# Strided layouts for the stationary activation tiles, and interleaved weight columns for the gate and output-projection groups

A Trainium2 kernel in Tile, reviewed for correctness before it was run.

## The reference

~~~python
import math
import jax, jax.numpy as jnp
from jax import lax
import numpy as np
D_MODEL = 4096
BATCH = 1
SEQ = 256
DEPTH = 1
MIX_WIDTH = D_MODEL
ML_HEADS = 8
ML_DV = MIX_WIDTH // 2 // ML_HEADS
ML_DQK = ML_DV // 2
ML_WIDTH = ML_HEADS * ML_DV
ML_QK_WIDTH = ML_HEADS * ML_DQK
ML_CHUNK = 64
ML_CONV = 4
NSA_HEADS = 16
NSA_HD = (MIX_WIDTH - ML_WIDTH) // NSA_HEADS
NSA_GROUPS = 4
NSA_HPG = NSA_HEADS // NSA_GROUPS
NSA_WIDTH = NSA_HEADS * NSA_HD
NSA_KV_WIDTH = NSA_GROUPS * NSA_HD
CMP_STRIDE = 16
CMP_LEN = 2 * CMP_STRIDE
CMP_HIDDEN = 2 * NSA_HD
SEL_LEN = 64
SEL_TOPK = 16
SEL_QBLOCK = 64
WIN = 512
WIN_QBLOCK = 128
N_BRANCH = 3
REL_BUCKETS = 32
REL_MAX_DIST = 128
PLE_DIM = 256
EPS = 1e-6
NEG_INF = -1e30
FORCE_SCORE = 1e4
IN_SPLITS = (ML_QK_WIDTH, ML_QK_WIDTH, ML_WIDTH, ML_WIDTH, ML_WIDTH, ML_HEADS, ML_HEADS,
             NSA_WIDTH, NSA_KV_WIDTH, NSA_KV_WIDTH, NSA_KV_WIDTH, NSA_KV_WIDTH,
             NSA_KV_WIDTH, NSA_KV_WIDTH, NSA_HEADS * N_BRANCH, NSA_WIDTH)
IN_WIDTH = sum(IN_SPLITS)
kernel_name = 'hymba_mlstm_nsa_block'
def _split(u, widths):
    offs = np.cumsum(widths)[:-1].tolist()
    return jnp.split(u, offs, axis=-1)
def _rmsnorm(x, w):
    xf = x.astype(jnp.float32)
    y = xf * lax.rsqrt(jnp.mean(xf * xf, axis=-1, keepdims=True) + EPS)
    return (y * w.astype(jnp.float32)).astype(x.dtype)
def _causal_conv(x, w):
    K, S = w.shape[0], x.shape[1]
    xp = jnp.pad(x, ((0, 0), (K - 1, 0), (0, 0)))
    return sum(xp[:, j:j + S] * w[j] for j in range(K))
def _rel_bucket(dist):
    n = jnp.maximum(dist, 0)
    max_exact = REL_BUCKETS // 2
    nf = jnp.maximum(n, 1).astype(jnp.float32)
    large = max_exact + (jnp.log(nf / max_exact) / math.log(REL_MAX_DIST / max_exact)
                         * (REL_BUCKETS - max_exact)).astype(jnp.int32)
    large = jnp.minimum(large, REL_BUCKETS - 1)
    return jnp.where(n < max_exact, n, large)
def _masked_softmax(scores, mask):
    s = jnp.where(mask, scores, NEG_INF)
    return jnp.where(mask, jax.nn.softmax(s, axis=-1), 0.0)
def _mlstm(q, k, v, log_i, log_f):
    B, S, NH, _ = q.shape
    nc = S // ML_CHUNK
    def to_chunks(a):
        a = a.astype(jnp.float32).reshape((B, nc, ML_CHUNK) + a.shape[2:])
        return jnp.swapaxes(jnp.moveaxis(a, 1, 0), 2, 3)
    tril = jnp.tril(jnp.ones((ML_CHUNK, ML_CHUNK), dtype=bool))
    def step(carry, xs):
        C, n, m = carry
        qc, kc, vc, li, lf = xs
        b = jnp.cumsum(lf, axis=-1)
        D = jnp.where(tril, b[..., :, None] - b[..., None, :] + li[..., None, :], -jnp.inf)
        a = b + m[..., None]
        m_t = jnp.maximum(a, jnp.max(D, axis=-1))
        Dw = jnp.exp(D - m_t[..., None])
        inter = jnp.exp(a - m_t)
        sc = jnp.einsum('bhtd,bhsd->bhts', qc, kc) * Dw
        num = inter[..., None] * jnp.einsum('bhtd,bhdv->bhtv', qc, C) + jnp.einsum('bhts,bhsv->bhtv', sc, vc)
        den = inter * jnp.einsum('bhtd,bhd->bht', qc, n) + jnp.sum(sc, axis=-1)
        h = num / jnp.maximum(jnp.abs(den), jnp.exp(-m_t))[..., None]
        bL = b[..., -1]
        w = bL[..., None] - b + li
        m_new = jnp.maximum(bL + m, jnp.max(w, axis=-1))
        wk = jnp.exp(w - m_new[..., None])
        decay = jnp.exp(bL + m - m_new)
        C_new = decay[..., None, None] * C + jnp.einsum('bhs,bhsd,bhsv->bhdv', wk, kc, vc)
        n_new = decay[..., None] * n + jnp.einsum('bhs,bhsd->bhd', wk, kc)
        return (C_new, n_new, m_new), h
    init = (jnp.zeros((B, NH, ML_DQK, ML_DV), jnp.float32),
            jnp.zeros((B, NH, ML_DQK), jnp.float32),
            jnp.zeros((B, NH), jnp.float32))
    _, h = lax.scan(step, init, (to_chunks(q), to_chunks(k), to_chunks(v),
                                 to_chunks(log_i), to_chunks(log_f)))
    h = jnp.moveaxis(jnp.swapaxes(h, 2, 3), 0, 1)
    return h.reshape(B, S, NH, ML_DV)
def _compress(x, pe, w1, w2):
    B, S, G, hd = x.shape
    seg = x.reshape(B, S // CMP_STRIDE, CMP_STRIDE, G, hd)
    blk = jnp.concatenate([seg[:, :-1], seg[:, 1:]], axis=2) + pe[:, None, :]
    blk = jnp.moveaxis(blk, 2, 3).reshape(B, -1, G, CMP_LEN * hd)
    return jax.nn.silu(blk @ w1) @ w2
def _nsa(q, kc, vc, ks, vs, kwin, vwin, g, q_norm_w, k_norm_w,
         pe_k, pe_v, k_w1, k_w2, v_w1, v_w2, rel_bias):
    B, S = q.shape[:2]
    G, Hg, hd = NSA_GROUPS, NSA_HPG, NSA_HD
    scale = hd ** -0.5
    t = jnp.arange(S)
    qg = _rmsnorm(q.reshape(B, S, G, Hg, hd), q_norm_w)
    kcmp = _rmsnorm(_compress(kc.reshape(B, S, G, hd), pe_k, k_w1, k_w2), k_norm_w[0])
    vcmp = _compress(vc.reshape(B, S, G, hd), pe_v, v_w1, v_w2)
    n_cmp = S // CMP_STRIDE - 1
    cmp_start = jnp.arange(n_cmp) * CMP_STRIDE
    dist_c = t[:, None] - (cmp_start + CMP_LEN - 1)[None, :]
    bias_c = rel_bias[_rel_bucket(dist_c)].reshape(S, n_cmp, G, Hg).transpose(2, 3, 0, 1)
    sc = jnp.einsum('bsghd,bcgd->bghsc', qg, kcmp).astype(jnp.float32) * scale + bias_c.astype(jnp.float32)
    p_c = _masked_softmax(sc, dist_c >= 0)
    o_c = jnp.einsum('bghsc,bcgd->bsghd', p_c.astype(vcmp.dtype), vcmp)
    n_sel = S // SEL_LEN
    sel_start = jnp.arange(n_sel) * SEL_LEN
    overlap = ((cmp_start[:, None] < sel_start[None, :] + SEL_LEN)
               & (cmp_start[:, None] + CMP_LEN > sel_start[None, :])).astype(jnp.float32)
    imp = jnp.einsum('bghsc,cn->bgsn', p_c, overlap)
    cur = (t // SEL_LEN)[:, None]
    blk_i = jnp.arange(n_sel)[None, :]
    forced = (blk_i == 0) | (blk_i == cur) | (blk_i == cur - 1)
    imp = jnp.where(forced, FORCE_SCORE, imp)
    imp = jnp.where(blk_i > cur, NEG_INF, imp)
    k_top = min(SEL_TOPK, n_sel)
    _, idx = lax.top_k(imp, k_top)
    ks_b = _rmsnorm(ks.reshape(B, n_sel, SEL_LEN, G, hd), k_norm_w[1]).transpose(0, 3, 1, 2, 4)
    vs_b = vs.reshape(B, n_sel, SEL_LEN, G, hd).transpose(0, 3, 1, 2, 4)
    nqb = S // SEL_QBLOCK
    q_blocks = jnp.moveaxis(qg.reshape(B, nqb, SEL_QBLOCK, G, Hg, hd), 1, 0)
    idx_blocks = idx.reshape(B, G, nqb, SEL_QBLOCK, k_top).transpose(2, 0, 1, 3, 4)
    t_blocks = t.reshape(nqb, SEL_QBLOCK)
    tbl = rel_bias.reshape(REL_BUCKETS, G, Hg).transpose(1, 0, 2)
    bi = jnp.arange(B)[:, None, None, None]
    gi = jnp.arange(G)[None, :, None, None]
    n_keys = k_top * SEL_LEN
    def sel_block(args):
        qb, ib, tb = args
        kg = ks_b[bi, gi, ib].reshape(B, G, SEL_QBLOCK, n_keys, hd)
        vg = vs_b[bi, gi, ib].reshape(B, G, SEL_QBLOCK, n_keys, hd)
        pos = (ib[..., None] * SEL_LEN + jnp.arange(SEL_LEN)).reshape(B, G, SEL_QBLOCK, n_keys)
        dist = tb[:, None] - pos
        bias = jnp.moveaxis(tbl[gi, _rel_bucket(dist)], -1, 2)
        s = jnp.einsum('bqghd,bgqkd->bghqk', qb, kg).astype(jnp.float32) * scale + bias.astype(jnp.float32)
        pr = _masked_softmax(s, (dist >= 0)[:, :, None])
        return jnp.einsum('bghqk,bgqkd->bqghd', pr.astype(vg.dtype), vg)
    o_s = lax.map(sel_block, (q_blocks, idx_blocks, t_blocks))
    o_s = jnp.moveaxis(o_s, 0, 1).reshape(B, S, G, Hg, hd)
    nwb = S // WIN_QBLOCK
    n_back = WIN // WIN_QBLOCK
    def band(a):
        ap = jnp.pad(a, ((0, 0), (WIN, 0), (0, 0), (0, 0))).reshape(B, nwb + n_back, WIN_QBLOCK, G, hd)
        return jnp.concatenate([ap[:, j:j + nwb] for j in range(n_back + 1)], axis=2)
    kwb = band(_rmsnorm(kwin.reshape(B, S, G, hd), k_norm_w[2]))
    vwb = band(vwin.reshape(B, S, G, hd))
    qw = qg.reshape(B, nwb, WIN_QBLOCK, G, Hg, hd)
    kw_len = (n_back + 1) * WIN_QBLOCK
    qi = jnp.arange(WIN_QBLOCK)
    ki = jnp.arange(kw_len)
    dist_w = qi[:, None] + WIN - ki[None, :]
    k_abs = jnp.arange(nwb)[:, None, None] * WIN_QBLOCK - WIN + ki[None, None, :]
    mask_w = (dist_w >= 0) & (dist_w < WIN) & (k_abs >= 0)
    bias_w = rel_bias[_rel_bucket(dist_w)].reshape(WIN_QBLOCK, kw_len, G, Hg).transpose(2, 3, 0, 1)
    s = jnp.einsum('bnqghd,bnkgd->bnghqk', qw, kwb).astype(jnp.float32) * scale + bias_w.astype(jnp.float32)
    pr = _masked_softmax(s, mask_w[None, :, None, None])
    o_w = jnp.einsum('bnghqk,bnkgd->bnqghd', pr.astype(vwb.dtype), vwb).reshape(B, S, G, Hg, hd)
    gs = jax.nn.sigmoid(g.reshape(B, S, G, Hg, N_BRANCH))
    o = gs[..., 0:1] * o_c + gs[..., 1:2] * o_s + gs[..., 2:3] * o_w
    return o.reshape(B, S, NSA_WIDTH)
def setup_inputs(seed: int = 0) -> dict:
    key = jax.random.key(seed)
    ks = jax.random.split(key, 20)
    L = DEPTH
    def nrm(k, shape, s):
        return s * jax.random.normal(k, shape, jnp.float32)
    return {
        'x': nrm(ks[0], (BATCH, SEQ, D_MODEL), 1.0),
        'p': nrm(ks[1], (DEPTH, BATCH, SEQ, PLE_DIM), 1.0),
        'norm_w': 1.0 + nrm(ks[2], (L, D_MODEL), 0.05),
        'w_in': nrm(ks[3], (L, D_MODEL, IN_WIDTH), D_MODEL ** -0.5),
        'ml_conv_w': nrm(ks[4], (L, ML_CONV, 2 * ML_QK_WIDTH), ML_CONV ** -0.5),
        'ml_i_bias': nrm(ks[5], (L, ML_HEADS), 0.1),
        'ml_f_bias': 3.0 + nrm(ks[6], (L, ML_HEADS), 0.5),
        'ml_head_norm_w': 1.0 + nrm(ks[7], (L, ML_HEADS, ML_DV), 0.05),
        'nsa_q_norm_w': 1.0 + nrm(ks[8], (L, NSA_HD), 0.05),
        'nsa_k_norm_w': 1.0 + nrm(ks[9], (L, N_BRANCH, NSA_HD), 0.05),
        'cmp_pe_k': nrm(ks[10], (L, CMP_LEN, NSA_HD), 0.1),
        'cmp_pe_v': nrm(ks[11], (L, CMP_LEN, NSA_HD), 0.1),
        'cmp_k_w1': nrm(ks[12], (L, CMP_LEN * NSA_HD, CMP_HIDDEN), (CMP_LEN * NSA_HD) ** -0.5),
        'cmp_k_w2': nrm(ks[13], (L, CMP_HIDDEN, NSA_HD), CMP_HIDDEN ** -0.5),
        'cmp_v_w1': nrm(ks[14], (L, CMP_LEN * NSA_HD, CMP_HIDDEN), (CMP_LEN * NSA_HD) ** -0.5),
        'cmp_v_w2': nrm(ks[15], (L, CMP_HIDDEN, NSA_HD), CMP_HIDDEN ** -0.5),
        'rel_bias': nrm(ks[16], (REL_BUCKETS, NSA_HEADS), 0.5),
        'w_out': nrm(ks[17], (L, MIX_WIDTH, D_MODEL), MIX_WIDTH ** -0.5),
        'ple_proj': nrm(ks[18], (L, PLE_DIM, D_MODEL), PLE_DIM ** -0.5),
        'ple_gate': nrm(ks[19], (L, D_MODEL, D_MODEL), D_MODEL ** -0.5),
    }
def reference(x, p, norm_w, w_in, ml_conv_w, ml_i_bias, ml_f_bias, ml_head_norm_w,
              nsa_q_norm_w, nsa_k_norm_w, cmp_pe_k, cmp_pe_v, cmp_k_w1, cmp_k_w2,
              cmp_v_w1, cmp_v_w2, rel_bias, w_out, ple_proj, ple_gate):
    B, S, _ = x.shape
    for layer in range(DEPTH):
        h = _rmsnorm(x, norm_w[layer])
        u = h @ w_in[layer]
        (ml_q, ml_k, ml_v, ml_o, ml_z, ml_i, ml_f,
         ns_q, ns_kc, ns_vc, ns_ks, ns_vs, ns_kw, ns_vw, ns_g, ns_z) = _split(u, IN_SPLITS)
        qk = jax.nn.silu(_causal_conv(jnp.concatenate([ml_q, ml_k], axis=-1), ml_conv_w[layer]))
        mq, mk = jnp.split(qk, 2, axis=-1)
        mq = mq.reshape(B, S, ML_HEADS, ML_DQK)
        mk = mk.reshape(B, S, ML_HEADS, ML_DQK) * (ML_DQK ** -0.5)
        mv = ml_v.reshape(B, S, ML_HEADS, ML_DV)
        log_i = (ml_i + ml_i_bias[layer]).astype(jnp.float32)
        log_f = jax.nn.log_sigmoid((ml_f + ml_f_bias[layer]).astype(jnp.float32))
        hm = _rmsnorm(_mlstm(mq, mk, mv, log_i, log_f).astype(x.dtype), ml_head_norm_w[layer])
        y_ml = hm.reshape(B, S, ML_WIDTH) * jax.nn.sigmoid(ml_o) * jax.nn.silu(ml_z)
        y_ns = _nsa(ns_q, ns_kc, ns_vc, ns_ks, ns_vs, ns_kw, ns_vw, ns_g,
                    nsa_q_norm_w[layer], nsa_k_norm_w[layer], cmp_pe_k[layer], cmp_pe_v[layer],
                    cmp_k_w1[layer], cmp_k_w2[layer], cmp_v_w1[layer], cmp_v_w2[layer],
                    rel_bias) * jax.nn.silu(ns_z)
        x = x + jnp.concatenate([y_ml, y_ns], axis=-1) @ w_out[layer]
        x = x + jax.nn.sigmoid(x @ ple_gate[layer]) * (p[layer] @ ple_proj[layer])
    return x
_drawn_inputs = setup_inputs
def setup_inputs(seed=0):
    import zlib
    import numpy as np
    out = dict(_drawn_inputs(seed))
    spreads = {}
    factors = {'ml_i_bias': 64.0,
     'ml_head_norm_w': 5.669,
     'nsa_q_norm_w': 8.0,
     'nsa_k_norm_w': 8.0,
     'cmp_pe_k': 8.0,
     'cmp_pe_v': 5.381,
     'rel_bias': 6.063}
    for name, (base, spread) in spreads.items():
        noise = np.random.default_rng([zlib.crc32(name.encode()), seed]).standard_normal(out[name].shape)
        drawn = base * np.exp(spread * noise) if base else spread * noise
        out[name] = __import__('jax').numpy.asarray(drawn.astype(out[name].dtype))
    for name, factor in factors.items():
        out[name] = (out[name] * factor).astype(out[name].dtype)
    return out
~~~

## The kernel before

This version passed the check below.

Parts that the change does not touch are left out, as marked.

~~~python
from collections import deque
from contextlib import ExitStack
import numpy as np
import concourse.bass as bass
import concourse.tile as tile
from concourse import mybir
from concourse._compat import with_exitstack
from concourse.masks import make_identity
F32 = mybir.dt.float32
F32R = mybir.dt.float32r
AF = mybir.ActivationFunctionType
OP = mybir.AluOpType
AX = mybir.AxisListType
S = 256
D = 4096
EPS = 1e-6
NEG = -1e30
NCMP = 15
HD = 128
COLS = {"kc": 10256, "vc": 10768, "ks": 11280, "vs": 11792, "kw": 12304, "vw": 12816}
COLS.update({f"nq{i}": 8208 + 512 * i for i in range(4)})
COLS.update({f"mq{i}": 512 * i for i in range(2)})
COLS.update({f"mk{i}": 1024 + 512 * i for i in range(2)})
COLS.update({f"mv{i}": 2048 + 512 * i for i in range(4)})
GATES = [("nz", 0), ("nz", 1), ("mz", 0), ("mo", 0), ("mz", 1), ("mo", 1)]
GATE0 = {"nz": 13376, "mz": 6144, "mo": 4096}
PAIRS = [("kc", "vc"), ("ks", "kw"), ("vs", "vw"), ("mv0", "mv1"), ("mv2", "mv3")]
SINGLES = ["nq0", "nq1", "nq2", "nq3", "mq0", "mk0", "mq1", "mk1"]
P1, P2, P3, P4, P5 = range(-11, -6)
LOOK = 3
RAWB = 6
MIXED = (3, 5, 7, 9, 11, 13)
MORE = 1
def _plan(head, mixed, between, tail):
    p = [("C", k) for k in head]
    for m, k in zip(mixed, between):
        ms = m if isinstance(m, tuple) else (m,)
        p += [("a", x) for x in ms] + [("C", k)] + [("c", x) for x in ms]
    return p + [("C", k) for k in tail]
PROJ = [("p", 0), ("p", 1)]
FULL = _plan((0,), (3, 5, 7, (9, 11), 13, 1), (2, 4, 6, 8, 10, 12), (14, 15))
SHIFT = _plan((0,), MIXED, (1, 2, 4, 6, 8, 10), (12, 14, 15))
PLANS = {g: FULL for g in (-5, -4, -3, -2, 1, 2)}
# ... lines 44 to 51 left out
HOMES = {
# ... lines 53 to 66 left out
def hymba_block(ctx: ExitStack, tc: tile.TileContext, a, out: bass.AP):
    nc = tc.nc
    MM = nc.tensor.matmul
    cp = ctx.enter_context(tc.tile_pool(name="consts", bufs=1))
    sm_ = ctx.enter_context(tc.tile_pool(name="smalls", bufs=1))
    wk = ctx.enter_context(tc.tile_pool(name="work", bufs=1))
    psp = ctx.enter_context(tc.tile_pool(name="psum", bufs=1, space=bass.MemoryType.PSUM))
    drp = ctx.enter_context(tc.tile_pool(name="dram", bufs=1, space=bass.MemoryType.DRAM))
    ctx.enter_context(tc.manual_schedule())
    def bank(bset, i, shape):
        if bset:
            return side(i, shape)
        return psp.tile(shape, F32, tag=f"mm{i // 2}", name=f"mm{i // 2}", bufs=2)
    def side(i, shape):
        return psp.tile(shape, F32, tag=f"sd{i}", name=f"sd{i}")
    def utile(shape):
        return wk.tile(shape, F32, tag="u", name="u", bufs=3)
    def sqtile(shape):
        return wk.tile(shape, F32, tag="sq", name="sq")
    def stile(shape):
        return wk.tile(shape, F32, tag="s", name="s", bufs=3)
    def pttile(shape):
        return wk.tile(shape, F32, tag="pt", name="pt", bufs=2)
    def small(shape, tag, bufs=2):
        return sm_.tile(shape, F32, tag=tag, name=tag, bufs=bufs)
    def const(name, shape):
        t = cp.tile(shape, F32, name=name + "_c")
        nc.gpsimd.dma_start(t, a[name])
        return t
    sm_.tile([128, 16], F32, name="pad")
    nw = cp.tile([128, 32], F32, name="nw")
# ... lines 98 to 102 left out
    for _ in range(2):
        MM(wps, warm[:, 128:256], warm, start=True, stop=True)
    idn = cp.tile([128, 128], F32, name="idn")
    make_identity(nc, idn)
    epst = cp.tile([128, 1], F32, name="epst")
    nc.gpsimd.memset(epst, EPS)
    ones = cp.tile([8, 128], F32, name="ones")
    nc.gpsimd.memset(ones, 1.0)
    rel33 = cp.tile([33, 16], F32, name="rel33")
# ... lines 112 to 122 left out
    w2 = wk.tile([128, 4, 128], F32, tag="w2", name="w2")
    nc.gpsimd.dma_start(w2, a["w2"])
    rt = cp.tile([128, 2], F32, name="rt")
    cw = cp.tile([128, 3], F32, name="cw")
    biasc = cp.tile([128, 23, 16], F32, name="biasc")
    nc.gpsimd.memset(biasc[:, 15:23], NEG)
    gi = cp.tile([128, 2, 64], F32, name="gi")
    sg = cp.tile([128, 2, 48], F32, name="sg")
    kct = cp.tile([128, 4, NCMP], F32, name="kct")
    vcmp = wk.tile([128, 4, 128], F32, tag="vcmp", name="vcmp")
    mrow = cp.tile([8, 256], F32, name="mrow")
    gt = cp.tile([128, 3, 8], F32, name="gt")
    em = cp.tile([128, 2, 8], F32, name="em")
    hss = cp.tile([128, 2, 8], F32, name="hss")
    rr = cp.tile([128, 2, 8], F32, name="rr")
    mrow_d = drp.tile([8, 256], F32, name="mrow_d")
    rext_d = drp.tile([16, 384], F32, name="rext_d")
# ... lines 140 to 143 left out
    def step(queues=None):
        for queue in queues or (urgent, fifo):
            while queue:
# ... lines 147 to 149 left out
                except StopIteration:
                    queue.popleft()
        return False
    def step_dry():
        for g in list(dry):
            got = next(g, g)
            if got is g:
                dry.remove(g)
            elif got == "wait":
                continue
            return True
# ... lines 161 to 175 left out
    def t_rms():
        ssq = small([128, 2, 4], "ssq")
        def load(j):
            nat[j] = wk.tile([128, 2, 1024], F32, tag=f"nat{j % 2}", name=f"xn{j}")
# ... lines 180 to 200 left out
    def t_onehot():
        held["oh"] = wk.tile([33, 864], F32, tag="sq", name="oh")
# ... lines 203 to 231 left out
    def t_c2(us):
        for kv in range(2):
            u = us[1 - kv]
            ct = wk.tile([128, 4, 256], F32, tag="qt", name="ct", bufs=2)
# ... lines 236 to 243 left out
    def t_xp():
        while "ct" not in done:
            yield "wait"
        for q in range(4):
            if q % 2 == 0:
                both_q = wk.tile([128, 2, 8, 120], F32, tag=f"nat{q // 2}", name="xq")
# ... lines 250 to 329 left out
    def t_kk(us):
# ... lines 331 to 339 left out
        def norm(br):
            v = us[1 - br].rearrange("p t (h d) -> p (t h) d", d=128)
            nc.vector.reciprocal(ss[br], ss[br])
            nc.vector.tensor_tensor(v, v, ss[br][:, :, None].to_broadcast([128, 8, 128]), op=OP.mult)
        def keep(br, pp):
            kh, kl = held["kh"], held["kl"]
            c = cw[:, br + 1:br + 2]
# ... lines 347 to 366 left out
        for i, n in enumerate(("kh", "kl")):
            held[n] = wk.tile([128, 4, 2, 256], F32R, tag=f"nat{i}", name=n)
# ... lines 369 to 428 left out
    def t_nq(flag, g):
# ... lines 430 to 434 left out
        qh, ql = (wk.tile([128, 4, 256], F32R, tag="qt", name=n, bufs=2) for n in ("qh", "ql"))
# ... lines 436 to 442 left out
        def load_tb(h):
            tb[h] = wk.tile([128, 256], F32, tag="tb", name="tb", bufs=3)
# ... lines 445 to 537 left out
        def pv(i):
# ... lines 539 to 541 left out
            for b in range(2):
                for s in range(t + 1):
                    MM(o[t][:, h, :], ptb[i][:, b, s, :], v[:, s, b, g * 128:(g + 1) * 128],
                       start=(h == 0 and b == 0 and s == 0), stop=False)
            if h == 3:
                MM(o[t].rearrange("p h d -> p (h d)"), cm["pct"][:, t, :], cm["bd"].rearrange("p h d -> p (h d)"),
                   start=False, stop=True)
        def out_t(t):
            nc.scalar.activation(y[:, t, (g % 2) * 512:(g % 2) * 512 + 512], o[t].rearrange("p h d -> p (h d)"), AF.Copy)
# ... lines 551 to 554 left out
        for i in range(11):
# ... lines 556 to 563 left out
            if i < 8:
                behind.append(lambda i=i: (coef(i), scale(i)))
            if i == 9:
                if g % 2 == 0:
                    nat[2 + g // 2] = wk.tile([128, 2, 1024], F32, tag=f"nat{2 + g // 2}", name=f"y{2 + g // 2}")
# ... lines 569 to 574 left out
    def t_mqk(flag, k, j):
        yield
        u = held.pop(flag)
        pp = [transposed(u, 0), transposed(u, 1)]
        unread.remove(flag)
        c = utile([128, 4, 264])
        nc.gpsimd.memset(c[:, :, 0:3], 0.0)
        yield
        nc.scalar.activation(c[:, :, 3:131], pp[0], AF.Copy)
        nc.vector.tensor_copy(c[:, :, 131:259], pp[1])
        yield
        acc = sqtile([128, 4, 256])
# ... lines 587 to 593 left out
        r = wk.tile([128, 4, 256], F32, tag="qt", name="mqk", bufs=2)
# ... lines 595 to 597 left out
    def t_mlstm(j):
        q, k, v = held["m0"], held["m1"], held[f"mv{j}"]
        mbs = {}
        def load_m(hl):
            mbs[hl] = wk.tile([128, 2, 128], F32, tag="tb", name="mb", bufs=3)
# ... lines 603 to 606 left out
        y = nat[j] = wk.tile([128, 2, 1024], F32, tag=f"nat{j}", name=f"y{j}")
        yield
        st = [{} for _ in range(4)]
        def scores(hl):
            ps = st[hl]["ps"] = side(hl % 2, [128, 3, 128])
            MM(ps[:, 0:2, :].rearrange("p a b -> p (a b)"), k[:, hl, 0:128], q[:, hl, :], start=True, stop=True)
            MM(ps[:, 2, :], k[:, hl, 128:256], q[:, hl, 128:256], start=True, stop=True)
        def decay(hl):
            h, mb = 4 * j + hl, mbs.pop(hl)
            if hl + 2 < 4:
                load_m(hl + 2)
            w = st[hl]["w"] = stile([128, 3, 128])
            tm = st[hl]["tm"] = stile([128, 2, 128])
            nc.vector.tensor_tensor(tm, mb, future[:, None, :].to_broadcast([128, 2, 128]), op=OP.add)
            nc.scalar.activation(w[:, 1], mb[:, 1], AF.Exp, bias=gt[:, 1, h:h + 1], scale=-1.0)
        def decay2(hl):
            h, w, tm = 4 * j + hl, st[hl]["w"], st[hl]["tm"]
            nc.scalar.activation(w[:, 0], tm[:, 0], AF.Exp, bias=gt[:, 0, h:h + 1], scale=-1.0)
            nc.scalar.activation(w[:, 2], tm[:, 1], AF.Exp, bias=gt[:, 2, h:h + 1], scale=-1.0)
        def weigh(hl):
            sc = st[hl]["sc"] = pttile([128, 3, 128])
            nc.vector.scalar_tensor_tensor(sc, st[hl]["ps"], 128 ** -0.5, st[hl]["w"], op0=OP.mult, op1=OP.mult)
        def values(hl):
            sc = st[hl]["sc"]
            n = st[hl]["n"] = [side(2, [128, 257]), side(3, [128, 257])]
            MM(n[0], sc[:, 0], v[:, 0, hl, :], start=True, stop=True)
            MM(n[1], sc[:, 1], v[:, 0, hl, :], start=True, stop=False)
            MM(n[1], sc[:, 2], v[:, 1, hl, :], start=False, stop=True)
        def normal(hl):
            h, n = 4 * j + hl, st[hl]["n"]
            dn = small([128, 2], "dn")
            for t in range(2):
# ... lines 639 to 648 left out
        stages = (scores, decay, decay2, weigh, values, normal)
        for i in range(12):
            for hl in range(4):
                if 0 <= i - 2 * hl < 6:
                    stages[i - 2 * hl](hl)
            yield
        hs = slice(4 * j, 4 * j + 4)
        rsqrt(rr[:, :, hs], hss[:, :, hs], 256)
        done.add(f"ml{j}")
        yield
    sh, sl = [None] * 8, [None] * 8
    def new_stat(c):
        sh[c] = wk.tile([128, 4, 256], F32R, tag=f"sh{c}", name=f"sh{c}")
        sl[c] = wk.tile([128, 4, 256], F32R, tag=f"sl{c}", name=f"sl{c}")
    cb = {}
    def mixed_tiles(kp, which):
        tag, i = HOMES[which][kp]
        if tag == "pt":
            return [wk.tile([128, 4, 128], F32R, tag="pt", name="cb", bufs=2) for _ in range(2)]
        if i is None:
            t = wk.tile([128, 2, 4, 128], F32R, tag=tag, name="cb", **({"bufs": 2} if tag == "qt" else {}))
        else:
            if (which, tag) not in held:
                held[which, tag] = wk.tile([128, 2, 2, 4, 128], F32R, tag=tag, name="cb")
            t = held[which, tag][:, i]
        return t[:, 0], t[:, 1]
    def t_mix(kps, flag, after=None, gap=0):
        f = {}
        while after and after not in done:
            yield "wait"
        for i in range(len(kps) + 1):
            if i:
                nc.vector.tensor_sub(cb[flag, kps[i - 1]][1], f[i - 1], cb[flag, kps[i - 1]][0])
                done.add(f"{flag}{kps[i - 1] // 2}m")
            if i == len(kps):
                return
            c, b = kps[i] // 2, 2 * (kps[i] % 2)
            v = f[i] = stile([128, 4, 128])
            nc.vector.tensor_add(v.rearrange("p a t -> p (a t)"), sh[c][:, b:b + 2].rearrange("p k t -> p (k t)"),
                                 sl[c][:, b:b + 2].rearrange("p k t -> p (k t)"))
            for _ in range(1 + gap):
                yield
            nc.vector.tensor_sub(v[:, 3:0:-2], v[:, 1::-1], v[:, 3:0:-2])
            nc.vector.tensor_sub(v[:, 0], v[:, 0], v[:, 3])
            nc.vector.tensor_sub(v[:, 2], v[:, 2], v[:, 0])
            for _ in range(1 + gap):
                yield
            cb[flag, kps[i]] = mixed_tiles(kps[i], flag)
            nc.scalar.activation(cb[flag, kps[i]][0], v, AF.Copy)
            yield
    def t_stat(chunks, weighted, bset=1, pace=2, pause=0):
        def chunk(c, col0, gate, flag):
            src, o = nat[col0 // 1024], col0 % 1024
            scales = col0 // 128 in weighted
            pp = [bank(bset, 2 * (c % 2) + half, [128, 2, 256]) for half in range(2)]
            for i in range(4):
                for t in range(2):
                    k = o + i * 128
                    nc.tensor.transpose(pp[i // 2][:, i % 2, t * 128:(t + 1) * 128], src[:, t, k:k + 128], idn)
            yield
            new_stat(c)
            f = {}
            for half in range(2):
                p, hs = pp[half], slice(2 * half, 2 * half + 2)
                w = [hnw[:, col0 // 128 + 2 * half + i:col0 // 128 + 2 * half + i + 1] for i in range(2)] if scales else None
                if 2 * c + half in MIXED and c >= 4:
                    f[half] = stile([128, 4, 128])
                    if scales:
                        for i in range(2):
                            nc.scalar.activation(f[half][:, 2 * i:2 * i + 2].rearrange("p a t -> p (a t)"), p[:, i],
                                                 AF.Copy, scale=w[i])
                        nc.scalar.activation(sh[c][:, hs].rearrange("p k t -> p (k t)"),
                                             f[half].rearrange("p a t -> p (a t)"), AF.Copy)
                        continue
                    nc.scalar.activation(f[half].rearrange("p a t -> p (a t)"), p.rearrange("p a t -> p (a t)"), AF.Copy)
                if scales:
                    for i in range(2):
                        nc.scalar.activation(sh[c][:, 2 * half + i], p[:, i], AF.Copy, scale=w[i])
                else:
                    nc.scalar.activation(sh[c][:, hs], p, AF.Copy)
            yield
            for half in range(2):
                p, hs = pp[half], slice(2 * half, 2 * half + 2)
                if scales and half in f:
                    nc.vector.tensor_sub(sl[c][:, hs].rearrange("p k t -> p (k t)"),
                                         f[half].rearrange("p a t -> p (a t)"),
                                         sh[c][:, hs].rearrange("p k t -> p (k t)"))
                elif scales:
                    for i in range(2):
                        k = col0 // 128 + 2 * half + i
                        nc.vector.scalar_tensor_tensor(sl[c][:, 2 * half + i], p[:, i], hnw[:, k:k + 1],
                                                       sh[c][:, 2 * half + i], op0=OP.mult, op1=OP.subtract)
                else:
                    nc.vector.tensor_sub(sl[c][:, hs], p, sh[c][:, hs])
            done.add(flag)
            for v in f.values():
                nc.vector.tensor_sub(v[:, 3:0:-2], v[:, 1::-1], v[:, 3:0:-2])
                nc.vector.tensor_sub(v[:, 0], v[:, 0], v[:, 3])
                nc.vector.tensor_sub(v[:, 2], v[:, 2], v[:, 0])
            if not f:
                return
            yield
            for half, v in f.items():
                cb[flag[0], 2 * c + half] = mixed_tiles(2 * c + half, flag[0])
                nc.scalar.activation(cb[flag[0], 2 * c + half][0], v, AF.Copy)
            yield
            for half, v in f.items():
                nc.vector.tensor_sub(cb[flag[0], 2 * c + half][1], v, cb[flag[0], 2 * c + half][0])
            done.add(flag + "m")
        under_way, waiting = deque(), deque(chunks)
        while under_way or waiting:
            for _ in range(len(under_way)):
                g = under_way.popleft()
                if next(g, g) is not g:
                    under_way.append(g)
            if waiting and pause <= 0 and waiting[0][2] in done:
# ... lines 765 to 775 left out
    def wide_group(name, w, stat_flag, post, marks=None, after=None):
        flag = f"ev_{name}"
        box = {}
        prev = evq[-2] if len(evq) >= 2 else None
        evq.append(flag)
        def start():
            if prev:
                require(prev)
            box["ps"] = [bank(0, 2 - 2 * (SINGLES.index(name) % 2), [128, 512]) for _ in range(2)]
        for u in range(16):
            def mm(hi, lo, u=u):
                for j in range(2):
                    c, k = divmod(2 * u + j, 4)
                    first, last = (u == 0 and j == 0), (u == 15 and j == 1)
                    for s, m, st in ((sh, hi, first), (sl, hi, False)):
                        for t in range(2):
                            MM(box["ps"][t], s[c][:, k, t * 128:(t + 1) * 128], m[:, j, :], start=st, stop=False)
                    for t in range(2):
                        MM(box["ps"][t], sh[c][:, k, t * 128:(t + 1) * 128], lo[:, j, :], start=False, stop=last)
            def pre(u=u):
                if u == 0:
                    start()
                if stat_flag and u % 2 == 0:
                    require(f"{stat_flag}{u // 2}")
            def fin(u=u):
                if marks and u % 2:
                    done.add(f"{marks}{u // 2}")
                if u == 15:
                    post(box["ps"], flag)
            gemm_unit(w[u], mm, pre, fin)
            if after:
                after(u)
    def add(*gens):
        fifo.extend(gens)
    xraw = {}
    def split_x(k):
        c, kk = divmod(k, 4)
        if kk == 0:
            new_stat(c)
        x = xraw[c][:, kk]
        nc.scalar.activation(sh[c][:, kk], x, AF.Copy, scale=nw[:, k:k + 1])
        nc.vector.scalar_tensor_tensor(sl[c][:, kk], x, nw[:, k:k + 1], sh[c][:, kk],
                                       op0=OP.mult, op1=OP.subtract)
    def evac(ps, flag):
        while len(unread) > 1:
            assert step()
        urgent.append(t_evac(ps, flag))
    def p1_post(name):
        kind, i = name[:2], int(name[2:])
        def post(ps, flag):
            evac(ps, flag)
            if kind == "nq":
                add(t_nq(flag, i))
# ... lines 829 to 837 left out
    def small_group():
        flag = "ev_small"
        box = {}
        prev = evq[-2]
        evq.append(flag)
        def pre():
            require(prev)
            box["ps"] = bank(0, 0, [128, 512])
        for u in range(4):
            def mm(hi, lo, u=u):
                for j in range(8):
                    c, k = divmod(8 * u + j, 4)
                    MM(box["ps"][:, 0:256], hi[:, j], sh[c][:, k], start=(u == 0 and j == 0), stop=False)
                    MM(box["ps"][:, 0:256], hi[:, j], sl[c][:, k], start=False, stop=(u == 3 and j == 7))
            gemm_unit(a["w_small"][u], mm, pre if u == 0 else None,
                      (lambda: urgent.append(t_fold(box["ps"], flag))) if u == 3 else None, kind="narrow")
    cbox = {}
    def cmp_unit(u):
# ... lines 856 to 860 left out
        def mm(raw, _):
            o = cbox["ps"]
            for j in range(2):
                l = 2 * u + j
                for kv in range(2):
                    MM(o[64 * kv:64 * kv + 60], xq[l // 8][:, l % 8, 60 * kv:60 * kv + 60],
                       raw[:, j, 256 * kv:256 * kv + 256], start=(l == 0), stop=(l == 31))
        gemm_unit(a["w1"][u], mm, pre, (lambda: urgent.append(t_cmp_a(cbox["ps"]))) if u == 15 else None, kind="raw")
    def t_p():
        pr = utile([128, 2, 256])
        nc.gpsimd.dma_start(pr, a["p"])
        yield
        ph, pl = (wk.tile([128, 2, 256], F32R, tag=tag, name=n) for n, tag in (("ph", "w2"), ("pl", "vcmp")))
# ... lines 874 to 878 left out
    def load_x(g):
        nat[g] = wk.tile([128, 2, 1024], F32, tag=f"nat{g}", name=f"x1_{g}")
# ... lines 881 to 899 left out
    def t_x1_own(g, own):
        while f"mix{g}" not in done:
            yield
        for j in range(2):
# ... lines 904 to 909 left out
    def t_in_oth(g, oth):
        p1, q5, q6, p7 = (o.t for o in oth)
        same[g] = (lambda x: x.rearrange("p (h d) -> p h d", d=256)) if g in (P4, P5) else (lambda x: x)
        f = same[g]
        if g in (P1, P2):
            us = held[f"u{g}"] = [utile([128, 2, 512]), utile([128, 2, 512])]
            d = dst[g] = lambda j, t: us[j][:, t]
        elif g == P3:
            kept = held["v"] = wk.tile([128, 2, 2, 512], F32, tag="b", name="vsw")
            d = dst[g] = lambda j, t: kept[:, t, 1 - j]
        else:
            n = g - P4
            mv = wk.tile([128, 2176 if n == 0 else 2080], F32, tag="ab"[n], name="mv")
            kept = held[f"mv{n}"] = mv[:, 0:2056].rearrange("p (t h d) -> p t h d", t=2, h=4)
            nc.gpsimd.memset(kept[:, :, :, 256:257], 1.0)
            d = dst[g] = lambda j, t: kept[:, t, 2 - 2 * j:4 - 2 * j, 0:256]
        x, v = stile([128, 512]), stile([128, 512])
        nc.scalar.activation(x, q6, AF.Copy)
# ... lines 928 to 937 left out
    def t_in_own(g, own):
# ... lines 939 to 951 left out
        if g == P1:
            add(t_c2(held.pop(f"u{g}")), t_small_a())
            dry.extend([t_xp(), t_mix((1,), "u", "xq3")])
        elif g == P2:
            add(t_tables(), t_kk(held.pop(f"u{g}")))
        elif g == P4:
            add(t_cmp_b(), t_small_b())
        elif g == P5:
            add(t_mlstm(1))
            dry.extend([t_mix((9,), "x"), t_mix((11, 3, 5, 1), "x", "ml1", gap=1)])
# ... lines 962 to 977 left out
    def t_out_own(g, own, us, pj):
        while f"mix{g}" not in done:
            yield
        x1 = nat[g - 4]
        if g == 7:
            parts = [(j, t, c) for j in range(2) for t in range(2)
                     for c in ((slice(0, 256), slice(256, 512)) if t and j else (slice(0, 512),))]
            for i in range(len(parts) + 1):
                if i < len(parts):
                    j, t, c = parts[i]
                    nc.vector.tensor_add(us[j][:, t, c], own[t][j].t[:, c], us[j][:, t, c])
# ... lines 989 to 1012 left out
    def t_gate_own(g, own, us):
        while f"mix{g}" not in done:
            yield
        for j in range(2):
# ... lines 1017 to 1019 left out
        yield
        kind, i = GATES[g + 6]
        y = nat[2 + i] if kind == "nz" else nat[i]
        for j in range(2):
# ... lines 1024 to 1036 left out
    def emit(seq):
        for acc, s, m in seq:
            MM(acc.t, s, m, start=acc.i == 0, stop=acc.i == acc.n - 1)
            acc.i += 1
    def pair_group(g, w, stat):
# ... lines 1042 to 1062 left out
                while fifo:
                    step([fifo])
                shut[0] = f"oth{g}"
            else:
                require(f"own{g - 1}" if g > -6 else "ml1")
            require(f"{stat}7")
            if g >= 4:
                require(f"pj{g}")
            for i in range(4):
                oth[i].t = bank(1 - bset, i, [128, 512])
        def blocks(kp):
            c, b = kp // 2, 2 * (kp % 2)
            return lambda k, t: (sh[c][:, b + k, t * 128:(t + 1) * 128], sl[c][:, b + k, t * 128:(t + 1) * 128])
        def product(acc, st, hi, lo):
            return [(acc, st[0], hi), (acc, st[1], hi), (acc, st[0], lo)]
        def both(*products):
            emit([p for ps in zip(*products) for p in ps])
        def mixed(kp, i):
            s = mixset if (mixset, kp) in cb else "w"
            return cb[s, kp][0][:, i], cb[s, kp][1][:, i]
        def new_activations(g, chunks, b):
            if g < 0:
                add(t_stat([(c, (c * 512 + 2048) % 4096, f"p1_{c}", f"y{c}") for c in chunks], range(16), b, pace=1 + b, pause=2 - 2 * b))
            else:
                add(t_stat([(c, c * 512, f"p2_{c}", f"r{c}") for c in chunks], (), b, pace=1 + b, pause=2 - 2 * b))
            if b:
                add(t_mix((3, 5, 7, MORE), "y", gap=2) if g < 0 else t_mix((3, 5, 7), "r", gap=2))
        def finish(kp):
            if g in (-1, 3):
                left[kp // 2] -= 1
                if not left[kp // 2]:
                    done.add(f"p{1 + (g == 3)}_{kp // 2}")
        first, first_a = [True], [True]
        def unit(src, split, mm, kp=None, opens=False, post=None):
            def pre():
                if first[0]:
                    start()
                    first[0] = False
                if kp is not None:
                    require(f"{mixset}{kp // 2}m" if opens else f"{stat}{kp // 2}")
                if opens and first_a[0]:
                    start_oth()
                    first_a[0] = False
            units.append(dict(src=src, mm=mm, pre=pre, post=post, kind="pair", split=split))
        def sums(kp, k):
# ... lines 1108 to 1115 left out
        def split_and_sum(r, kp=None):
# ... lines 1117 to 1119 left out
            return hl
        def c_unit(kp, k, last):
            split = split_and_sum
            def mm(hi, lo):
                bl = blocks(kp)
                if last:
                    tail.append((bl, k, hi, lo))
                    if len(tail) < (4 if g == 7 else 2):
                        return
                    if g < -6:
# ... lines 1130 to 1145 left out
        def a_units(kp):
# ... lines 1147 to 1159 left out
            unit(w[kp, 1], split2, mm2, kp, True)
        def c_units(kp, last):
            def mm1(hi, lo):
                both(product(oth[3], mixed(kp, 1), hi[:, 0], lo[:, 0]),
# ... lines 1164 to 1167 left out
            def post():
                finish(kp)
                if last:
                    urgent.append(t_in_oth(g, oth) if g < -6 else t_x1_oth(g, oth) if 0 <= g < 4 else t_out_oth(g, oth, us))
                    if g in (-1, 3):
                        new_activations(g, range(2), 0)
            unit(None, lambda _: split_and_sum(raw[kp][0], kp), mm1)
            unit(None, lambda _: split_and_sum(raw[kp][1], kp), mm2, post=post)
        def p_unit(j):
            box = {}
            def pre():
                require("p")
                require(f"own{g - 1}")
                if g == 4:
                    require("r7")
                box["ps"] = [bank(1 - bset, 2 * j + t, [128, 512]) for t in range(2)]
            def mm(hi, lo):
                ps, ph, pl = box["ps"], held["ph"], held["pl"]
                for t in range(2):
                    tk = slice(t * 128, (t + 1) * 128)
                    for k in range(2):
                        MM(ps[t], ph[:, k, tk], hi[:, k, :], start=(k == 0), stop=False)
                        MM(ps[t], pl[:, k, tk], hi[:, k, :], start=False, stop=False)
                        MM(ps[t], ph[:, k, tk], lo[:, k, :], start=False, stop=(k == 1))
            def t_pj():
                if j == 0:
                    pj[0] = wk.tile([128, 2, 2, 512], F32, tag="a", name="pj")
                for t in range(2):
                    nc.scalar.activation(pj[0][:, j, t], box["ps"][t], AF.Copy)
                if j == 1:
                    done.add(f"pj{g}")
# ... lines 1199 to 1262 left out
    def load(n):
# ... lines 1264 to 1268 left out
        raws[n] = wk.tile([128, 8, 64] if units[n]["kind"] == "narrow" else [128, 2, 512], F32, tag="raw", name="raw", bufs=RAWB)
# ... lines 1270 to 1275 left out
    def split_tiles():
        return (wk.tile([128, 2, 512], F32R, tag="whi", name="whi", bufs=LOOK + 1),
                wk.tile([128, 2, 512], F32R, tag="wlo", name="wlo", bufs=LOOK + 1))
    def split_all(r, keep=False):
        hi, lo = split_tiles()
        nc.scalar.activation(hi, r, AF.Copy)
        nc.vector.tensor_sub(lo, r, hi)
        held_raw[0] -= not keep
        return hi, lo
    def split_one(r):
# ... lines 1286 to 1294 left out
    def split(n):
# ... lines 1296 to 1318 left out
        elif units[n]["kind"] == "narrow":
            hl = wk.tile([128, 8, 128], F32R, tag="whi", name="whl", bufs=LOOK + 1)
# ... lines 1321 to 1323 left out
            held_raw[0] -= 1
        elif units[n]["kind"] == "pair":
            splits[n] = units[n]["split"](r)
        else:
            splits[n] = split_all(r)
    N = len(units)
    loads = deque(n for n in range(N) if units[n]["src"] is not None)
    def load_some():
        while loads and held_raw[0] < RAWB:
# ... lines 1333 to 1339 left out
    for n in range(N):
        un, now[0] = units[n], n
        late = un.get("late")
        if n + LOOK < N and not late:
            split(n + LOOK)
        while behind:
# ... lines 1346 to 1356 left out
        if n >= 3:
            step([urgent])
            if shut[0] is None or shut[0] in done:
                step([fifo])
            step_dry()
    while step() or step_dry():
        pass
def _bucket(dist):
    n = np.maximum(dist, 0)
    nf = np.maximum(n, 1).astype(np.float32)
    large = 16 + (np.log(nf / np.float32(16)) / np.float32(np.log(8.0)) * np.float32(16)).astype(np.int32)
    return np.where(n < 16, n, np.minimum(large, 31))
def _onehot():
    d = np.concatenate([np.arange(384) - 128, np.arange(480) - 255])
    o = np.zeros((33, d.size), np.float32)
    o[np.where(d < 0, 32, _bucket(d)), np.arange(d.size)] = 1.0
    return o
def _blocks(w, cols):
    k = w.shape[0]
    o = np.empty((len(cols), k // 256, 128, 2, 512), w.dtype)
    for g, c in enumerate(cols):
        b = w[:, c:c + 512]
        o[g] = b.reshape(k // 256, 2, 128, 512).transpose(0, 2, 1, 3)
    return o
def _pairs(w):
    return np.ascontiguousarray(w.reshape(16, 2, 128, -1, 2, 512)[:, :, :, :, ::-1].transpose(3, 0, 1, 2, 4, 5))
def _layout(i):
    x = i["x"][0]
    w_in = i["w_in"][0]
    wide = [512 * n for n in range(8)]
    c = np.ascontiguousarray
    t = np.arange(256)[:, None]
    valid = (t >= 16 * np.arange(NCMP)[None] + 31).astype(np.float32)
    ar = {
        "x": c(x),
        "xt": c(x.T.reshape(8, 4, 128, 256).transpose(0, 2, 1, 3)),
        "w_in": _blocks(w_in, [COLS[n] for n in SINGLES]),
        "w_ip": _pairs(np.concatenate([w_in[:, COLS[n]:COLS[n] + 512] for p in PAIRS for n in p], 1)),
        "w_gate": _pairs(np.concatenate([w_in[:, GATE0[n] + 1024 * j:GATE0[n] + 1024 * j + 1024] for n, j in GATES], 1)),
        "w_out": _pairs(np.concatenate([i["w_out"][0][2048:], i["w_out"][0][:2048]])),
        "ple_gate": _pairs(i["ple_gate"][0]),
        "ple_proj": _blocks(i["ple_proj"][0], wide)[:, 0],
        "p": c(i["p"][0, 0].T.reshape(2, 128, 256).transpose(1, 0, 2)),
        "w_small": c(np.concatenate([w_in[:, 8192:8208], w_in[:, 13328:13376]], 1)
                     .reshape(4, 8, 128, 64).transpose(0, 2, 1, 3)),
        "w1": c(np.concatenate([i["cmp_k_w1"][0], i["cmp_v_w1"][0]], 1)
                .reshape(16, 2, 128, 512).transpose(0, 2, 1, 3)),
        "w2": c(np.concatenate([i["cmp_k_w2"][0], i["cmp_v_w2"][0]], 0).reshape(4, 128, 128).transpose(1, 0, 2)),
        "nw": c(i["norm_w"][0].reshape(32, 128).T),
        "rel": c(i["rel_bias"]),
        "onehot": _onehot(),
        "qnw": c(i["nsa_q_norm_w"][0].reshape(128, 1)),
        "knw": c(i["nsa_k_norm_w"][0].T),
        "pe": c(np.stack([i["cmp_pe_k"][0].T, i["cmp_pe_v"][0].T], 1)),
        "gbias": c(np.stack([i["ml_i_bias"][0], i["ml_f_bias"][0]], 1)),
        "mask01": c(valid.reshape(2, 128, NCMP).transpose(1, 0, 2)),
        "future": np.where(np.arange(128)[:, None] > np.arange(128)[None], np.float32(-NEG), np.float32(0)),
        "fold": np.concatenate([np.eye(64, dtype=np.float32)] * 2),
        "convw": c(i["ml_conv_w"][0].reshape(4, 16, 128).transpose(2, 1, 0)),
        "hnw": c(i["ml_head_norm_w"][0].reshape(16, 128).T),
    }
    return ar
def kernel(**inputs):
    import concourse.bacc as _bacc
    from concourse.bass_utils import run_bass_kernel_spmd as _run
    arrays = _layout({n: np.asarray(v) for n, v in inputs.items()})
    nc = _bacc.Bacc("TRN2", target_bir_lowering=False, num_devices=1, dynamic_dma_scratch_size=4096)
    args = {n: nc.dram_tensor(f"in_{n}", v.shape, mybir.dt.from_np(v.dtype), kind="ExternalInput").ap()
            for n, v in arrays.items()}
    out = nc.dram_tensor("out_x", (S, D), F32, kind="ExternalOutput").ap()
    with tile.TileContext(nc) as tc:
        hymba_block(tc, args, out)
    r = _run(nc, [{f"in_{n}": v for n, v in arrays.items()}], core_ids=[0])
    return r.results[0]["out_x"].reshape(1, S, D)
~~~

## The change

The change stores the high and low parts of the activations (`sh`, `sl`) with an element step of 1, 2 or 8 along tokens, chosen per chunk by `ROWSTEP`. Every reader goes through a common `[p, k, t, n]` view. For eight of the paired matmul groups the host interleaves the columns of each 512-wide weight block by `COLSTEP`, and the matmul reads them back in natural order with a strided moving operand. The arithmetic, accumulation order and outputs stay as they were, and only the operand access patterns differ.

~~~diff
--- before.py
+++ after.py
@@ -27,8 +27,10 @@
 PAIRS = [("kc", "vc"), ("ks", "kw"), ("vs", "vw"), ("mv0", "mv1"), ("mv2", "mv3")]
 SINGLES = ["nq0", "nq1", "nq2", "nq3", "mq0", "mk0", "mq1", "mk1"]
 P1, P2, P3, P4, P5 = range(-11, -6)
 LOOK = 3
+ROWSTEP = (1, 1, 2, 2, 8, 8, 1, 1)
+COLSTEP = {-5: 2, -4: 4, -3: 16, -2: 32, -1: 128, 0: 8, 1: 64, 2: 256}
 RAWB = 6
 MIXED = (3, 5, 7, 9, 11, 13)
 MORE = 1
 def _plan(head, mixed, between, tail):
@@ -657,10 +659,17 @@
         done.add(f"ml{j}")
         yield
     sh, sl = [None] * 8, [None] * 8
     def new_stat(c):
-        sh[c] = wk.tile([128, 4, 256], F32R, tag=f"sh{c}", name=f"sh{c}")
-        sl[c] = wk.tile([128, 4, 256], F32R, tag=f"sl{c}", name=f"sl{c}")
+        for s, n in ((sh, "sh"), (sl, "sl")):
+            x = wk.tile([128, 1024], F32R, tag=f"{n}{c}", name=f"{n}{c}")
+            step_ = ROWSTEP[c]
+            if step_ == 1:
+                s[c] = x.rearrange("p (k t n) -> p k t n", k=4, t=2)
+            elif step_ == 2:
+                s[c] = x.rearrange("p (k n t) -> p k t n", k=4, t=2)
+            else:
+                s[c] = x.rearrange("p (n k t) -> p k t n", k=4, t=2)
     cb = {}
     def mixed_tiles(kp, which):
         tag, i = HOMES[which][kp]
         if tag == "pt":
@@ -683,10 +692,9 @@
             if i == len(kps):
                 return
             c, b = kps[i] // 2, 2 * (kps[i] % 2)
             v = f[i] = stile([128, 4, 128])
-            nc.vector.tensor_add(v.rearrange("p a t -> p (a t)"), sh[c][:, b:b + 2].rearrange("p k t -> p (k t)"),
-                                 sl[c][:, b:b + 2].rearrange("p k t -> p (k t)"))
+            nc.vector.tensor_add(v.rearrange("p (k t) n -> p k t n", t=2), sh[c][:, b:b + 2], sl[c][:, b:b + 2])
             for _ in range(1 + gap):
                 yield
             nc.vector.tensor_sub(v[:, 3:0:-2], v[:, 1::-1], v[:, 3:0:-2])
             nc.vector.tensor_sub(v[:, 0], v[:, 0], v[:, 3])
@@ -707,21 +715,21 @@
                     nc.tensor.transpose(pp[i // 2][:, i % 2, t * 128:(t + 1) * 128], src[:, t, k:k + 128], idn)
             yield
             new_stat(c)
             f = {}
+            pp = [p.rearrange("p k (t n) -> p k t n", t=2) for p in pp]
             for half in range(2):
                 p, hs = pp[half], slice(2 * half, 2 * half + 2)
                 w = [hnw[:, col0 // 128 + 2 * half + i:col0 // 128 + 2 * half + i + 1] for i in range(2)] if scales else None
                 if 2 * c + half in MIXED and c >= 4:
                     f[half] = stile([128, 4, 128])
                     if scales:
                         for i in range(2):
-                            nc.scalar.activation(f[half][:, 2 * i:2 * i + 2].rearrange("p a t -> p (a t)"), p[:, i],
+                            nc.scalar.activation(f[half][:, 2 * i:2 * i + 2], p[:, i],
                                                  AF.Copy, scale=w[i])
-                        nc.scalar.activation(sh[c][:, hs].rearrange("p k t -> p (k t)"),
-                                             f[half].rearrange("p a t -> p (a t)"), AF.Copy)
+                        nc.scalar.activation(sh[c][:, hs], f[half].rearrange("p (k t) n -> p k t n", t=2), AF.Copy)
                         continue
-                    nc.scalar.activation(f[half].rearrange("p a t -> p (a t)"), p.rearrange("p a t -> p (a t)"), AF.Copy)
+                    nc.scalar.activation(f[half].rearrange("p (k t) n -> p k t n", t=2), p, AF.Copy)
                 if scales:
                     for i in range(2):
                         nc.scalar.activation(sh[c][:, 2 * half + i], p[:, i], AF.Copy, scale=w[i])
                 else:
@@ -729,11 +737,9 @@
             yield
             for half in range(2):
                 p, hs = pp[half], slice(2 * half, 2 * half + 2)
                 if scales and half in f:
-                    nc.vector.tensor_sub(sl[c][:, hs].rearrange("p k t -> p (k t)"),
-                                         f[half].rearrange("p a t -> p (a t)"),
-                                         sh[c][:, hs].rearrange("p k t -> p (k t)"))
+                    nc.vector.tensor_sub(sl[c][:, hs], f[half].rearrange("p (k t) n -> p k t n", t=2), sh[c][:, hs])
                 elif scales:
                     for i in range(2):
                         k = col0 // 128 + 2 * half + i
                         nc.vector.scalar_tensor_tensor(sl[c][:, 2 * half + i], p[:, i], hnw[:, k:k + 1],
@@ -788,11 +794,11 @@
                     c, k = divmod(2 * u + j, 4)
                     first, last = (u == 0 and j == 0), (u == 15 and j == 1)
                     for s, m, st in ((sh, hi, first), (sl, hi, False)):
                         for t in range(2):
-                            MM(box["ps"][t], s[c][:, k, t * 128:(t + 1) * 128], m[:, j, :], start=st, stop=False)
+                            MM(box["ps"][t], s[c][:, k, t], m[:, j, :], start=st, stop=False)
                     for t in range(2):
-                        MM(box["ps"][t], sh[c][:, k, t * 128:(t + 1) * 128], lo[:, j, :], start=False, stop=last)
+                        MM(box["ps"][t], sh[c][:, k, t], lo[:, j, :], start=False, stop=last)
             def pre(u=u):
                 if u == 0:
                     start()
                 if stat_flag and u % 2 == 0:
@@ -812,8 +818,9 @@
         c, kk = divmod(k, 4)
         if kk == 0:
             new_stat(c)
         x = xraw[c][:, kk]
+        x = x.rearrange("p (t n) -> p t n", t=2)
         nc.scalar.activation(sh[c][:, kk], x, AF.Copy, scale=nw[:, k:k + 1])
         nc.vector.scalar_tensor_tensor(sl[c][:, kk], x, nw[:, k:k + 1], sh[c][:, kk],
                                        op0=OP.mult, op1=OP.subtract)
     def evac(ps, flag):
@@ -1071,10 +1078,13 @@
             for i in range(4):
                 oth[i].t = bank(1 - bset, i, [128, 512])
         def blocks(kp):
             c, b = kp // 2, 2 * (kp % 2)
-            return lambda k, t: (sh[c][:, b + k, t * 128:(t + 1) * 128], sl[c][:, b + k, t * 128:(t + 1) * 128])
+            return lambda k, t: (sh[c][:, b + k, t], sl[c][:, b + k, t])
         def product(acc, st, hi, lo):
+            n = COLSTEP.get(g, 1)
+            if n > 1:
+                hi, lo = hi.rearrange("p (b a) -> p a b", a=n), lo.rearrange("p (b a) -> p a b", a=n)
             return [(acc, st[0], hi), (acc, st[1], hi), (acc, st[0], lo)]
         def both(*products):
             emit([p for ps in zip(*products) for p in ps])
         def mixed(kp, i):
@@ -1377,10 +1387,14 @@
     for g, c in enumerate(cols):
         b = w[:, c:c + 512]
         o[g] = b.reshape(k // 256, 2, 128, 512).transpose(0, 2, 1, 3)
     return o
-def _pairs(w):
-    return np.ascontiguousarray(w.reshape(16, 2, 128, -1, 2, 512)[:, :, :, :, ::-1].transpose(3, 0, 1, 2, 4, 5))
+def _pairs(w, g0=None):
+    o = np.ascontiguousarray(w.reshape(16, 2, 128, -1, 2, 512)[:, :, :, :, ::-1].transpose(3, 0, 1, 2, 4, 5))
+    for i in range(len(o) if g0 is not None else 0):
+        n = COLSTEP.get(g0 + i, 1)
+        o[i] = o[i].reshape(16, 2, 128, 2, n, 512 // n).swapaxes(-1, -2).reshape(16, 2, 128, 2, 512)
+    return o
 def _layout(i):
     x = i["x"][0]
     w_in = i["w_in"][0]
     wide = [512 * n for n in range(8)]
@@ -1391,10 +1405,10 @@
         "x": c(x),
         "xt": c(x.T.reshape(8, 4, 128, 256).transpose(0, 2, 1, 3)),
         "w_in": _blocks(w_in, [COLS[n] for n in SINGLES]),
         "w_ip": _pairs(np.concatenate([w_in[:, COLS[n]:COLS[n] + 512] for p in PAIRS for n in p], 1)),
-        "w_gate": _pairs(np.concatenate([w_in[:, GATE0[n] + 1024 * j:GATE0[n] + 1024 * j + 1024] for n, j in GATES], 1)),
-        "w_out": _pairs(np.concatenate([i["w_out"][0][2048:], i["w_out"][0][:2048]])),
+        "w_gate": _pairs(np.concatenate([w_in[:, GATE0[n] + 1024 * j:GATE0[n] + 1024 * j + 1024] for n, j in GATES], 1), -6),
+        "w_out": _pairs(np.concatenate([i["w_out"][0][2048:], i["w_out"][0][:2048]]), 0),
         "ple_gate": _pairs(i["ple_gate"][0]),
         "ple_proj": _blocks(i["ple_proj"][0], wide)[:, 0],
         "p": c(i["p"][0, 0].T.reshape(2, 128, 256).transpose(1, 0, 2)),
         "w_small": c(np.concatenate([w_in[:, 8192:8208], w_in[:, 13328:13376]], 1)
~~~

## The check

The check is the build for the chip, then a run in the instruction-level simulator with its race detector on. The run must end, and the outputs must be finite and agree with the reference within bounds. The ways it can end:

A. it passes
B. a data race: two accesses to the same memory (SBUF, PSUM or DRAM) that nothing orders, a PSUM bank conflict among them
C. a semaphore race: a wait that different increments can meet, or an increment or clear that is not ordered with a wait and can change what the wait sees
D. deadlock or hang: instructions wait on each other for ever, whether the build finds the cycle, the simulator stops, or the run times out
E. NaN or inf turns up in an output or on the way
F. wrong values: finite, but they differ from the reference by more than the check allows
G. a read of memory that was never written or still holds another tile's data, or an access out of bounds
H. the build refuses the kernel: no space, an operand or instruction that the hardware rules do not allow, or a check of the builder such as low-precision accumulation
I. the chip stops the program with an error

## The review, before the run

**Column permutation.** `_pairs` reshapes 512 columns to `(n, 512 // n)`, swaps the two axes and flattens. Column `a*(512/n)+b` therefore lands at `b*n+a`. `product` reads with `"p (b a) -> p a b", a=n`, whose element (a, b) is position `b*n+a`, streamed in the order `a*(512/n)+b`. That is the inverse.
- With n=256 the moving pattern is 256 by 2, step 256. All eight values divide 512.
- `g0` is tested with `is not None`, so `_pairs(..., 0)` is permuted too.
- The gate offset -6 agrees with `GATES[g + 6]`. `w_out` has four groups from 0. `w_ip` and `ple_gate` are not permuted, and no `COLSTEP` key lies in their ranges (-11..-7 and 4..7).

**Block sums of weights.** The fast matrix scheme adds 512-wide blocks before multiplying. Both blocks of a group share one permutation, so sums and the hi/lo split commute with it. Every visible matmul of a pair group passes through `product`. `p_unit` bypasses it, but serves only g≥4. The left-out bodies of `c_unit` and `a_units` cannot be read; a direct `MM` there would give wrong values.

**Row layout.** All three `ROWSTEP` views cover 1024 distinct elements.
- Step 1: offset `256k+128t+n`.
- Step 2: offset `256k+2n+t`.
- Step 8: offset `8n+2k+t`.

Writers and readers all index `[k, t, n]`:
- `split_x` reshapes `x` to (t, n).
- `t_stat` reshapes the PSUM tiles to `p k t n` after the transposes are issued.
- `t_mix` views `v` as `(k t) n`, so its block index is still `2k+t`. The later in-place subtractions on `v` see the old order.
- `blocks` and `wide_group` take `s[c][:, k, t]`, which is 128 columns with one step.
- `small_group` is unedited. `sh[c][:, k]` is now `[128, 2, 128]`, streamed t then n, which is still 256 columns in token order.

**Operand rules.** Partitions still come from dim 0 alone. The largest per-partition pattern is three dims (`sl[c][:, hs]` at step 2), and the DVE scalar-operand page of the Trainium skill describes a tensor-tensor layout of three 3-D patterns. The largest steps are 256 elements, far below the 16-bit limit. The stationary step of 8 is one plain dim.

**Least trusted place.** `emit` issues `MM(acc.t, s, m)` with a `[128, 512]` output and a `[128, n, 512/n]` moving operand. `small_group` does likewise with 256 against 2 by 128. If the builder compares shapes rather than element counts, or restricts the step of a float32r moving operand, the build refuses the kernel. Counts agree: 512 against 512 and 256 against 256, and innermost counts stay even (2 at n=256). No supplied rule forbids this, but no visible earlier matmul shows it accepted.

**Ordering.** At step 8, ACT may write `sh[c][:, 1]` while DVE reads `sh[c][:, 0]`. The bytes interleave but are disjoint. The passing version already does this in `t_mqk`, where `c[:, :, 0:3]`, `c[:, :, 3:131]` and `c[:, :, 131:259]` are written by three engines with interleaved spans. Coarser tracking would only add waits on earlier instructions. Transposed views that defeat the overlap test are a small remaining race risk.

**Slots and lifetime.** A `[128, 1024]` tile has the size of the old `[128, 4, 256]`, with the same tags and the same creation order, sh before sl. Keeping only a view is established practice (`held[f"mv{n}"]`). The `done`/`require` flags, DMA counts, PSUM banks and start/stop flags are untouched, so no new deadlock or semaphore hazard appears.

**Uninitialised reads.** Each chunk writes all four k and both t in full. The two halves of `t_stat` and the four `split_x` calls cover 1024 of 1024 elements.

**Numerics.** The same products are added in the same order, so results should be bit-identical.

Chances: A 0.76, B 0.03, C 0.01, D 0.01, E 0.01, F 0.05, G 0.02, H 0.10, I 0.01.

Forecast: A

## The result

The version passed the check. It also gave the right result on a Trainium2 chip.

## Which parts matter

Each of these was run through the same check:

- the change without its part at lines 661 to 688 (from `sh[c] = wk.tile([128, 4, 256], F32R, tag=f"sh{c}", name=f"sh{c}")`) of the kernel before: was refused by the build ("AssertionError: matmul output partition dimension mismatch: expected 1 (lhsT free dimension), but got 128 /   line 1354, in hymba_block: un["mm"](*splits.pop(n)) /   line 1145, in mm: both(*(product(own[t][j], bl(k, t), hi[:, j], lo[:, j]) for t in range(2)))")
- the change without its part at lines 733 to 794 (from `nc.vector.tensor_sub(sl[c][:, hs].rearrange("p k t -> p (k t)"),`) of the kernel before: was refused by the build ("IndexError: slice (Some(0), Some(128), None) for dimension 2 is out of range [0, 2] for [128, 4, 2, 128] /   line 1444, in kernel: hymba_block(tc, args, out) /   line 1362, in hymba_block: un["mm"](*splits.pop(n))")

## Why

The version holds because each side of the change is an exact inverse of the other, and every consumer that needed the new view was moved to it. The full version passed, race detector included, and gave the right result on the chip.

**Weight columns.** For a block with `n = COLSTEP[g]`, `_pairs` moves column `a*(512/n)+b` to position `b*n+a`. `product` views the block with `hi.rearrange("p (b a) -> p a b", a=n)`. Its element (a, b) is position `b*n+a`, streamed in the order `a*(512/n)+b`, so the products land in PSUM in natural column order.

At n=256 the innermost run is two elements with a step of 256. Splitting and summing weight blocks act position by position, and both blocks of a group share one permutation, so those stages are unaffected.

The likely slip here is the guard. `if g0 is not None` permutes `w_out`, whose offset is 0. A plain truth test would leave groups 0, 1 and 2 unpermuted while `product` still read them with steps 8, 64 and 256. Shapes would agree and values would be wrong (not run).

**Activation tiles.** The three `ROWSTEP` views give offsets `256k+128t+n`, `256k+2n+t` and `8n+2k+t`. Each covers all 1024 elements once. Because writers and readers index `[k, t, n]`, the storage order cancels out. Both trimmed runs show that the view and its readers must change together:

- Without the part at lines 661 to 688, the tile is still `[128, 4, 256]` while `blocks` reads `sh[c][:, b + k, t]`. That picks one column where 128 are needed, and the build answers "matmul output partition dimension mismatch: expected 1 (lhsT free dimension), but got 128".
- Without the part at lines 733 to 794, `wide_group` still slices `t * 128:(t + 1) * 128`. On the new view, dimension 2 has size 2, and the build answers "slice (Some(0), Some(128), None) for dimension 2 is out of range [0, 2] for [128, 4, 2, 128]".

Both slips end loudly because the rank or the size of a dimension changed. A wrong formula inside `new_stat` that still covered each element once would simply cancel, since nothing reads the raw order in the printed lines.

**PSUM view in `t_stat`.** `pp` is rearranged to `p k t n` only after the transposes have been emitted with `pp[i // 2][:, i % 2, t * 128:(t + 1) * 128]`. Placed earlier, that slice would meet a dimension of size 2 and fall out of range as in the second trimmed run (not run).

**Operand shapes.** A `[128, 512]` output with a `[128, n, 512/n]` moving operand in `emit`, and 256 columns against `[128, 2, 128]` in the unedited `small_group`, were both accepted by the build. The full version decides this.

**Slots and ordering.** `[128, 1024]` has the bytes of the old tile, under the same tags and in the same order, `sh` before `sl`. Only views are kept in `s[c]`. At step 8, writes for different `k` interleave in memory but are disjoint, and the race detector found nothing.

**Not settled.** No run separates `ROWSTEP` from `COLSTEP`, or one step value from another. No timing is shown for either layout, and the bodies left out rest on the pass and the chip run alone.

## On a chip

A simulator pass leaves open whether TensorE walks float32r stationary operands with steps up to 8 and moving operands with steps up to 256 as simulated: the SBUF page of the Trainium skill reports multi-dimension matmul reads for bfloat16 only. The chip run closed that for the values; the cost stays open, since the same page says each access that crosses to a new 16-byte line pays a penalty and no times are shown.

## The review in hindsight

The forecast was right. The deciding step was working both layouts out as offsets: "lands at `b*n+a`" against the streamed order, and the three views "cover 1024 distinct elements". From there it listed the writers and readers and found them all indexing `[k, t, n]`.

It named the multi-dimension moving operand as the least trusted place and gave H 0.10, because "no visible earlier matmul shows it accepted". That was a fair doubt: in the printed lines the earlier kernel flattens its matmul operands where they have two free dimensions, as in `cm["bd"].rearrange("p h d -> p (h d)")`. The build accepted the new form.

It met its worry about interleaved disjoint writes with a precedent in `t_mqk` and left a small race risk for transposed views; the race detector found no race. Apart from a direct `MM` in the left-out bodies, which it said would give wrong values, it did not say which half-done edits would be refused by the build and which would pass silently; the trimmed runs show two that are refused.

## What to carry to other kernels

When a tile's storage order changes, write the offset formula of each view, confirm that it covers every element once, and then check that every reader and writer uses the same index order. Leaving the allocation or some of the readers on the old shape was refused by the build in both trimmed runs here, because the rank or a dimension's size had changed. When data is permuted on the host, check that the permuting side and the reading side pick the same groups with the same factor; the shapes stay equal there, so they cannot show a mismatch.
